# A change to a kernel

A Trainium2 kernel in raw Bass. Each change is traced through the code before it is run; then its result is given, and at the end why.

## The inputs

From the reference program:

~~~python
D_MODEL = 1024
BATCH = 1
SEQ = 2048
DEPTH = 1
HEAD_DIM = 64
ATTN_GROUPS = ((128, 1), (512, 4), (2048, 16))
N_ATTN_GROUPS = len(ATTN_GROUPS)
HEADS_PER_GROUP = 8
N_ATTN_HEADS = N_ATTN_GROUPS * HEADS_PER_GROUP
ATTN_OUT_WIDTH = HEADS_PER_GROUP * HEAD_DIM
QKV_WIDTH = 3 * N_ATTN_HEADS * HEAD_DIM
BLOCK = 128
REL_BUCKETS = 32
REL_MAX_DIST = 2048
SSM_WIDTH = D_MODEL // 2
SSM_GROUP = 16
SSM_GROUPS = SSM_WIDTH // SSM_GROUP
SSM_STATE = 64
IN_WIDTH = QKV_WIDTH + SSM_WIDTH + 2 * D_MODEL
N_EXPERTS = 32
TOP_K = 4
D_FF = D_MODEL
SWIGLU_LIMIT = 7.0
SWIGLU_ALPHA = 1.702
EPS = 1e-6
kernel_name = "hybrid_dilated_attn_s5_moe_block"
~~~

The reference program's inputs, by name, type and shape:

~~~text
x: float32 [1, 2048, 1024]
g_mix: float32 [1, 1024]
w_in: float32 [1, 1024, 7168]
q_gain: float32 [1, 3, 64]
k_gain: float32 [1, 3, 64]
rel_bias: float32 [32, 24]
ssm_a_re: float32 [1, 32, 64]
ssm_a_im: float32 [1, 32, 64]
ssm_log_dt: float32 [1, 32]
ssm_b_re: float32 [1, 32, 64, 16]
ssm_b_im: float32 [1, 32, 64, 16]
ssm_c_re: float32 [1, 32, 16, 64]
ssm_c_im: float32 [1, 32, 16, 64]
ssm_d: float32 [1, 512]
w_glu: float32 [1, 512, 512]
b_glu: float32 [1, 512]
w_attn_proj: float32 [1, 512, 1024]
w_ssm_proj: float32 [1, 512, 1024]
w_out: float32 [1, 1024, 1024]
g_ffn: float32 [1, 1024]
w_router: float32 [1, 1024, 32]
b_router: float32 [1, 32]
w_gate_up: float32 [1, 32, 1024, 2048]
b_gate_up: float32 [1, 32, 2048]
w_down: float32 [1, 32, 1024, 1024]
b_down: float32 [1, 32, 1024]
~~~

## The kernel

This version passes the check below. Parts that the changes do not touch are left out, as marked.

~~~python
# ... lines 1 to 3 stand in the diff
from concourse import mybir
ALU = mybir.AluOpType
ACT = mybir.ActivationFunctionType
AX = mybir.AxisListType
F32 = mybir.dt.float32
F32R = mybir.dt.float32r
I32 = mybir.dt.int32
U32 = mybir.dt.uint32
ds = bass.ds
P = 128
D = 1024
KD = D // P
S = 2048
NT = S // P
DH = 64
GROUPS = ((128, 1), (512, 4), (2048, 16))
HG = 8
AW = HG * DH
NFT = AW // P
QKV = 3 * len(GROUPS) * AW
EPS = 1e-6
CH = 512
NCH = S // CH
NBLK = CH // P
MASKED = 1e30
BUCKETS, MAX_DIST = 32, 2048
STEPS_W = 384
RW = DH + 2
SW = 512
SG, SC, SN = 32, 16, 64
PAIRS = SG // 2
TS = 16
NC = S // TS
NE = 32
TOPK = 4
FF = 1024
# ... lines 40 to 46 stand in the diff
SLOTS = NE * REGION + LARGE
DUMP = S + LARGE
# ... lines 49 to 54 stand in the diff
        self.nc, self.ctx, self.tag, self.taken, self.cleared = nc, ctx, tag, [], []
        ctx.callback(self.give_back)
    def sb(self, name, shape, dt=F32):
        return self.ctx.enter_context(self.nc.sbuf_tensor(f"{self.tag}_{name}", list(shape), dt))
    def ps(self, name, shape=(P, 512), dt=F32):
        return self.ctx.enter_context(self.nc.psum_tensor(f"{self.tag}_{name}", list(shape), dt))
    def sem(self, name):
        self.taken.append(self.nc.alloc_semaphore(f"{self.tag}_{name}"))
        return self.taken[-1]
    def give_back(self):
        for sem in self.cleared:
            self.nc.release_semaphore(sem)
        Tools.used = Tools.used + self.taken
    def clear_used(self, pool):
        for sem in Tools.used:
            pool.sem_clear(sem)
        self.cleared, Tools.used = Tools.used, []
    def sems(self, names):
        return [self.sem(n) for n in names.split()]
class Steps:
    def __init__(self, eng, sem, base=0):
        self.eng, self.sem, self.base, self.n = eng, sem, base, 0
    def __call__(self, ins):
        self.n += 1
        ins.then_inc(self.sem, 1)
        self.eng.wait_ge(self.sem, self.base + self.n)
def stop_until(eng, sem, value, tick):
    eng.wait_ge(sem, value)
    eng.sem_inc(tick, 1)
def on_rows(row, n):
    return row.rearrange("(a w) -> a w", a=1).to_broadcast([n, row.shape[0]])
def make_constants(nc, ident, upper, ones):
    with ExitStack() as ctx:
        t_ = Tools(nc, ctx, "cst")
# ... lines 89 to 101 left out
def project(nc, x, g_row, w_in, ident, ssm, rel_bias, onehot, prm, rho, s5_d, rows_d, rep_d, u_d, qkv_d, gate_d,
# ... lines 103 to 112 left out
    NG = len(GROUPS)
# ... lines 114 to 124 left out
    with ExitStack() as ctx:
# ... lines 126 to 144 left out
        (g_in, ss_ready, ms_ready, rms_ready, rstd_ready, h_ready, turned, hh_ready, hl_ready, wh_ready, wl_ready,
         w_free, mm, o_ready, summed, sq_ready, hss_ready, hms_ready, hrms_ready, hrstd_ready) = t_.sems(
            "g_in ss_ready ms_ready rms_ready rstd_ready h_ready turned hh_ready hl_ready wh_ready wl_ready "
            "w_free mm o_ready summed sq_ready hss_ready hms_ready hrms_ready hrstd_ready")
# ... lines 149 to 157 left out
        def place(t, at, *shape):
            n = int(np.prod(shape))
            v = t[:, at:at + n]
# ... lines 161 to 170 left out
        hot = [t[0:BUCKETS + 1, at:at + STEPS_W] for t, at in ((xt[0], 128), (xt[1], 0), (xt[1], 512))]
        rows = [t[0:HG, at:at + STEPS_W] for t, at in ((xt[2], 0), (xt[2], 512), (gb, 0))]
# ... lines 173 to 187 left out
        before = [sum(k == Q for k in kinds[:n]) for n in range(len(kinds) + 1)]
# ... lines 189 to 193 left out
        with nc.Block() as block:
            @block.gpsimd
            def _(pool):
                t_.clear_used(pool)
                go = Steps(pool, step_p)
                pool.wait_ge(turned, 2 * NT)
# ... lines 200 to 234 left out
            def _(sp):
# ... lines 236 to 242 left out
                def load_x(b):
                    if b >= XR:
                        sp.wait_ge(turned, 2 * (b - XR) + 2)
# ... lines 246 to 258 left out
                def load_maps():
                    sp.wait_ge(turned, 2 * NT)
# ... lines 261 to 345 left out
            def _(pe):
                def turn(b):
                    pe.wait_ge(h_ready, b + 1)
                    for h in range(2):
# ... lines 350 to 354 left out
                        last.then_inc(turned, 1)
# ... lines 356 to 415 left out
            def _(act):
                act.dma_start(gb[:, :], on_rows(g_row, P)).then_inc(g_in, 16)
# ... lines 418 to 429 left out
                def high(b):
                    for h in range(2):
                        act.wait_ge(turned, 2 * b + h + 1)
# ... lines 433 to 444 left out
                def leave(n):
# ... lines 446 to 454 left out
                    else:
# ... lines 456 to 461 left out
                        act.activation(ot[n % OR][:, :], po[n % OB][:, :],
                                       ACT.Sigmoid if kind == GATE else ACT.Copy).then_inc(o_ready, 1)
# ... lines 464 to 473 left out
                for m in range(NM):
                    for t in range(NT):
# ... lines 476 to 487 left out
                        if (m, t) == (MAPS, 9):
                            act.wait_ge(decay_known, 1)
                            act.activation(rho[:, :], lre, ACT.Exp, scale=float(TS)).then_inc(rho_ready, 1)
                leave(NM * NT - 1)
            @block.vector
            def _(dve):
                tt, tsc, stt = dve.tensor_tensor, dve.tensor_scalar, dve.scalar_tensor_tensor
                def mean(b):
# ... lines 496 to 499 left out
                    tt(ms[:, z], ss[:, 2 * (b % 2):2 * (b % 2) + 1], ss[:, 2 * (b % 2) + 1:2 * (b % 2) + 2],
                       ALU.add).then_inc(summed, 1)
                    dve.wait_ge(summed, b + 1)
                    tsc(ms[:, z], ms[:, z], 1.0 / D, EPS, ALU.mult, ALU.add).then_inc(ms_ready, 1)
                def normalise(b):
# ... lines 505 to 508 left out
                    if b == 0:
                        dve.wait_ge(g_in, 16)
                    stt(xt[b % XR][:, :], xt[b % XR][:, :], rstd[:, z], gb[:, :], ALU.mult, ALU.mult).then_inc(h_ready, 1)
                def low(b):
                    for h in range(2):
                        part = (slice(None), slice(4 * h, 4 * h + 4), slice(b * P, (b + 1) * P))
                        dve.wait_ge(hh_ready, 2 * b + h + 1)
                        tt(hl[part], pt[h][:, :].rearrange("p (k n) -> p k n", k=4), hh[part].bitcast(F32),
# ... lines 517 to 555 left out
                def maps():
                    t4 = vv[8:12]
# ... lines 558 to 566 left out
                    for c in (C1, C2, C3):
                        go(stt(vv[1], vv[2], -c, vv[1], ALU.mult, ALU.add))
# ... lines 569 to 575 left out
                    for k in (5, 4, 3, 2):
                        cmul(vv[4], vv[5], vv[0], vv[1], vv[2], vv[3], t4)
                        tsc(vv[2], vv[4], 1 / k, 1.0, ALU.mult, ALU.add)
                        go(tsc(vv[3], vv[5], 1 / k, None, ALU.mult))
                    cmul(vv[4], vv[5], vv[0], vv[1], vv[2], vv[3], t4)
                    for _ in range(HALVINGS):
                        stt(t4[0], vv[4], 2.0, vv[4], ALU.add, ALU.mult)
                        tt(t4[1], vv[5], vv[5], ALU.mult)
                        go(stt(t4[2], vv[4], 1.0, vv[5], ALU.add, ALU.mult))
                        tt(vv[4], t4[0], t4[1], ALU.subtract)
                        go(tsc(vv[5], t4[2], 2.0, None, ALU.mult))
                    er, ei = vv[4][:, one], vv[5][:, one]
                    s4 = [t[:, one] for t in t4]
# ... lines 589 to 624 left out
                def table(b):
# ... lines 626 to 640 left out
                    dve.sem_inc(tab_ready, 1)
# ... lines 642 to 705 left out
def s5(nc, u_d, ident, rho, s5_d, y_out, loads):
# ... lines 707 to 712 left out
    with ExitStack() as ctx:
# ... lines 714 to 733 left out
        tab_in, map_in, cpad_in, f_in, y_stored = ([t_.sem(f"{n}{z}") for z in range(2)] for n in (
            "tab_in", "map_in", "cpad_in", "f_in", "y_stored"))
# ... lines 736 to 739 left out
        with nc.Block() as block:
            @block.sync
            def _(sp):
                tokens = u_d.rearrange("(p j) c -> p j c", j=TS)
                def load_tok(f):
                    parts = 2 if f == 0 else 1
                    for part in range(parts):
                        cols = slice(f * P + part * P // parts, f * P + (part + 1) * P // parts)
                        sp.dma_start(tok[:, :, cols], tokens[:, :, cols]).then_inc(half_in if part else tok_in[f], 16)
                def load_maps(b):
# ... lines 750 to 756 left out
                    sp.dma_start(tab[b % 2][:, :, :, :], tab_d[:, :, q, :]).then_inc(tab_in[b % 2], 16)
# ... lines 758 to 767 left out
                def store(b):
                    sp.wait_ge(o_saved, 4 * (b + 1))
                    sp.dma_start(y_out[:, b, :], yT[b % 2][:, :]).then_inc(y_stored[b % 2], 16)
# ... lines 771 to 790 left out
            def _(pool):
# ... lines 792 to 797 left out
                def order_half(h, loaded, done):
                    pool.wait_ge(loaded, 16)
                    pool.tensor_copy(ust[0][:, BP * h:BP * (h + 1), :, :],
                                     tok[:, :, h * P // 2:(h + 1) * P // 2].rearrange("p j (g c) -> p g j c", c=SC)).then_inc(done, 1)
# ... lines 802 to 917 left out
            def _(dve):
                tt, stt = dve.tensor_tensor, dve.scalar_tensor_tensor
                go = Steps(dve, step_v)
                def scan(b):
# ... lines 922 to 929 left out
                    dve.wait_ge(tab_in[z], 16 * (b // 2) + 16)
# ... lines 931 to 946 left out
                    for h in range(2):
                        rows = slice(SN * h, SN * (h + 1))
                        tt(st[z][rows, h, 0, :, 1:], rt[0][rows, :, 0:n], rt[1][rows, :, 0:n], ALU.subtract)
                        last = stt(st[z][rows, h, 1, :, 1:], rt[2][rows, :, 0:n], -1.0, rt[3][rows, :, 0:n], ALU.mult,
                                   ALU.subtract)
                    go(last)
                    dve.sem_inc(st_ready, 1)
# ... lines 954 to 969 left out
def bucket_onehot():
    hot = np.zeros((BUCKETS + 1, len(GROUPS), STEPS_W), np.float32)
    exact = BUCKETS // 2
    for g, (window, dilation) in enumerate(GROUPS):
        steps = 2 * P - 1 - np.arange(STEPS_W)
        inside = (steps >= 0) & (steps <= window // dilation)
        dist = np.clip(steps, 0, None) * dilation
# ... lines 977 to 985 left out
def attention(nc, qkv_d, gains, rep_d, ident, pieces, spare, early, rows0, y_src, att_d):
    NB, PR = 6, 3
    AO = 4
# ... lines 989 to 994 left out
    with ExitStack() as ctx:
        t_ = Tools(nc, ctx, "att")
        bias = [early[:, :].rearrange("p (h s) -> p h s", h=HG)]
        bias += [t_.sb(f"bias{g}", [P, HG, 2 * P]) for g in range(1, len(GROUPS))]
# ... lines 999 to 1023 left out
        with nc.Block() as block:
            @block.sync
            def _(sp):
# ... lines 1027 to 1032 left out
                def load_bias(g):
                    sp.dma_start(bias[g][:, :, :], shifted_bias(rep_d, g)).then_inc(bias_in[g], 16)
# ... lines 1035 to 1139 left out
            def _(act):
# ... lines 1141 to 1146 left out
                def probabilities(u):
                    n, j = divmod(u, PB)
                    off = first(n)
                    for e in range(2):
# ... lines 1151 to 1154 left out
                        act.activation(pp[u % 3][:, e, off:], sc[u % 3][:, e, off:], ACT.Exp, bias=ao[n % AO][:, h, DH:DH + 1],
                                       scale=-1.0, accum_out=ao[n % AO][:, h, DH + 1:DH + 2]).then_inc(p_ready, 1)
# ... lines 1157 to 1170 left out
            def _(dve):
# ... lines 1172 to 1179 left out
                def add_bias(u):
# ... lines 1181 to 1189 left out
                    for e in range(2):
                        h = 2 * j + e
                        dve.tensor_tensor_reduce(sc[u % 3][:, e, off:], sb[u % 3][:, e, off:],
                                                 bias[blocks[n][0]][:, h, off:], 1.0, MASKED, ALU.add, ALU.min,
# ... lines 1194 to 1209 left out
def mix(nc, ident, yT_d, att_d, gate_d, weights, b_glu, w_out, spare, early, rows0, x_rows, mixed_d):
    KA = AW // P
    NO = D // P
    NG = len(GROUPS)
    COMBINE_AT, TURN_AT, SPLIT_AT = ((2, 3, 4, 5), (0, 1, 3, 4)), ((3, 4, 5, 6), (1, 3, 4, 5)), (1, 0)
    GLU_AT = {2: (0, 1), 4: (2, 3)}
    GATED_AT, LOAD_AT = (3, 5), ((2, 3, 4, 5), (1, 2, 4, 5))
    GR, MR, OB = 3, 3, 4
    with ExitStack() as ctx:
# ... lines 1219 to 1225 left out
        sg = [spare[:, z * CH:(z + 1) * CH] for z in range(2)]
# ... lines 1227 to 1230 left out
        low, den, rden = ([spare[:, at + z * HG:at + (z + 1) * HG] for z in range(2)]
                          for at in (2 * CH + 2 * HG * n for n in range(3)))
        dif, wgt, part = ([spare[:, at + z * NG * HG:at + (z + 1) * NG * HG].rearrange("p (g h) -> p g h", g=NG)
                           for z in range(2)] for at in (2 * CH + 6 * HG + 2 * NG * HG * n for n in range(3)))
        comb, (m1, m2) = ([spare[:, at + n * AW:at + (n + 1) * AW] for n in range(2)] for at in (c_at, m_at))
# ... lines 1236 to 1241 left out
        (bg_in, y_in, yh_ready, yl_ready, glu_mm, sig, gated, y2h_ready, y2l_ready, step, added,
         dif_ready, w_ready, combined, turned, ah_ready, al_ready, mm, weighed_a, weighed_b, mx_ready, wo_in) = t_.sems(
            "bg_in y_in yh_ready yl_ready glu_mm sig gated y2h_ready y2l_ready step added "
            "dif_ready w_ready combined turned ah_ready al_ready mm weighed_a weighed_b mx_ready wo_in")
        with nc.Block() as block:
            @block.sync
            def _(sp):
# ... lines 1249 to 1278 left out
                for c in range(NCH):
                    for o in range(NO):
                        t = c * NO + o
                        at = LOAD_AT[c > 0]
                        if c + 1 < NCH and o in at and NBLK * (c + 1) + at.index(o) + 2 < NT:
                            load_att(NBLK * (c + 1) + at.index(o) + 2)
# ... lines 1285 to 1288 left out
                        if c == NCH - 1 and o < 4:
                            if o == 0:
                                sp.wait_ge(y2l_ready, KA * NCH)
                                sp.wait_ge(turned, NT)
# ... lines 1293 to 1305 left out
            def _(pe):
                def turn(n):
# ... lines 1308 to 1312 left out
                    last.then_inc(turned, 1)
                def glu(c, parts):
                    z = c % 2
                    for f in parts:
                        if KA * c + f >= 2:
                            pe.wait_ge(sig, KA * c + f - 1)
# ... lines 1319 to 1358 left out
            def _(act):
# ... lines 1360 to 1366 left out
                def sigmoid(c, f):
# ... lines 1368 to 1370 left out
                    act.activation(sg[f % 2][:, :], pg[f % 2][:, :], ACT.Sigmoid, bias=bg[:, f:f + 1]).then_inc(sig, 1)
# ... lines 1372 to 1381 left out
                def save(n):
                    act.wait_ge(turned, n + 1)
# ... lines 1384 to 1429 left out
            def _(dve):
# ... lines 1431 to 1435 left out
                def gate(c, f):
                    dve.wait_ge(sig, KA * c + f + 1)
                    tt(y[:, f, :], y[:, f, :], sg[f % 2][:, :], ALU.mult).then_inc(gated, 1)
# ... lines 1439 to 1453 left out
                def combine(n):
                    z = n % 2
                    dve.wait_ge(w_ready, n + 1)
                    for g in range(NG):
                        last = tt(part[z][:, g, :], wgt[z][:, g, :], a[z][g][:, :, DH + 1], ALU.mult)
                    chain(last)
                    chain(tt(den[z][:, :], part[z][:, 0, :], part[z][:, 1, :], ALU.add))
                    chain(tt(den[z][:, :], den[z][:, :], part[z][:, 2, :], ALU.add))
                    chain(dve.reciprocal(rden[z][:, :], den[z][:, :]))
                    chain(tt(part[z][:, :, :], wgt[z][:, :, :], rden[z][:, :].unsqueeze(1).to_broadcast([P, NG, HG]),
                             ALU.mult))
                    def weighted(dst, g):
                        return tt(dst[:, :].rearrange("p (h d) -> p h d", h=HG), a[z][g][:, :, 0:DH],
                                  part[z][:, g, :].unsqueeze(2).to_broadcast([P, HG, DH]), ALU.mult)
                    weighted(m1, 0)
                    weighted(m2, 1)
                    if n >= 2:
                        dve.wait_ge(turned, n - 1)
# ... lines 1472 to 1509 left out
                for c in range(NCH):
                    more = c + 1 < NCH
                    for o in range(NO):
                        n = NBLK * (c + 1)
                        at = COMBINE_AT[c > 0]
                        if more and o in at:
                            if at.index(o) == 0 or at[at.index(o) - 1] != GATED_AT[0]:
                                compare(n + at.index(o))
                            combine(n + at.index(o))
                        if more and o == SPLIT_AT[c > 0]:
                            split_y(c + 1)
                        if more and o == GATED_AT[0]:
                            compare(n + at.index(o) + 1)
# ... lines 1523 to 1539 left out
def route(nc, x, mixed_d, w, early, g_row, w_router, b_router, ident, upper, ones, acc_d, h2_d, slots_d,
          table_d):
    with ExitStack() as ctx:
# ... lines 1543 to 1565 left out
        both, upto, before, above = (t_.sb(n, [P, NK, NE]) for n in ("both", "upto", "before", "above"))
        row, ei, nth, kind, own, later, whole, at, pair = (t_.sb(n, [P, 1]) for n in (
            "row", "ei", "nth", "kind", "own", "later", "whole", "at", "pair"))
# ... lines 1569 to 1578 left out
        (wh_ready, wl_ready, mh_ready, ml_ready, c_in, iot, mm, x1_ready, step, ms_ready, rms_ready, h2_ready, turned, h2T_ready, lg_mm, ex_in,
         ex_ready, mask_ready, rank_mm, rank_read, pay_ready, pay_free, sc_out, cnt_mm, fin, tab_out) = t_.sems(
            "wh_ready wl_ready mh_ready ml_ready c_in iot mm x1_ready step ms_ready rms_ready h2_ready turned h2T_ready lg_mm ex_in "
            "ex_ready mask_ready rank_mm rank_read pay_ready pay_free sc_out cnt_mm fin tab_out")
        rows = lambda ap, t: ap[ds(t * P, P), :]
        with nc.Block() as block:
# ... lines 1585 to 1600 left out
            def _(act):
                act.sem_inc(h2T_ready, 2)
                for z in range(2):
                    act.sem_inc(x1_out[z], 16)
                    act.sem_inc(h2_out[z], 16)
# ... lines 1606 to 1611 left out
                def save(t):
                    for h in range(2):
                        act.wait_ge(turned, 2 * t + h + 3)
# ... lines 1615 to 1618 left out
                def gates(t):
                    act.wait_ge(ex_in, t + 2)
                    act.activation(ex[:, :], v8[:, 0:TOPK], ACT.Exp, bias=nbest[:, :],
# ... lines 1622 to 1656 left out
            def _(pe):
                pe.sem_inc(lg_mm, 1)
                pe.sem_inc(turned, 2)
# ... lines 1660 to 1672 left out
                def turn(t, z):
                    pe.wait_ge(h2_ready, t + 3)
                    for h in range(2):
# ... lines 1676 to 1680 left out
                        last.then_inc(turned, 1)
                def logits(t, part=range(KD)):
                    if part[0] == 0:
                        pe.wait_ge(h2T_ready, 2 * t + 4)
                        pe.wait_ge(ex_in, t + 1)
                    for k in part:
                        pe.matmul(pl[:, 0:NE], h2T[:, k, :], wr[:, k, :], start=(k == 0), stop=False)
                    if part[-1] == KD - 1:
# ... lines 1689 to 1718 left out
            def _(pool):
                pool.sem_inc(pay_free, 2)
# ... lines 1721 to 1729 left out
                with pool.Fori(0, NT // 2) as i:
                    for z in range(2):
# ... lines 1732 to 1737 left out
                        pool.sem_inc(pay_free, 1)
            @block.vector
            def _(dve):
                tt, tsc, stt = dve.tensor_tensor, dve.tensor_scalar, dve.scalar_tensor_tensor
                dve.sem_inc(x1_ready, 4)
                dve.sem_inc(h2_ready, 2)
                dve.sem_inc(ex_in, 1)
                dve.memset(chosen[:, :], 0.0)
                FRONT, PER = 2, 13
                def normalise(t, z, i, chain, first=False):
# ... lines 1748 to 1761 left out
                    dve.wait_ge(turned, 2 * t + 2)
                    stt(h2[z][:, :], x1[z][:, :], rstd[:, :], gb[:, :], ALU.mult, ALU.mult).then_inc(h2_ready, 1)
# ... lines 1764 to 1766 left out
                def choose(t, z, chain, more=False):
                    dve.wait_ge(lg_mm, t + 2)
                    chain(dve.tensor_copy(lg[:, :], pl[:, 0:NE]))
                    dve.sem_inc(tick, 1)
                    chain(dve.max(v8[:, :], lg[:, :]))
                    dve.sem_inc(tick, 1)
# ... lines 1773 to 1789 left out
                    chain(stt(slot[:, :], idx[:, :], float(REGION), rsel[:, :], ALU.mult, ALU.add))
# ... lines 1791 to 1825 left out
                for j in range(1, REGION // LARGE):
                    chain(stt(full[:, :], cnt[:, :], 2.0 * HALF + j * LARGE, full[:, :], ALU.is_gt, ALU.add))
                chain(stt(rest[:, :], full[:, :], -float(LARGE), cnt[:, :], ALU.mult, ALU.add))
                chain(tsc(two[:, :], rest[:, :], float(LARGE), None, ALU.is_gt))
                chain(stt(over[:, :], rest[:, :], -float(HALF), two[:, :], ALU.add, ALU.mult))
# ... lines 1831 to 1847 left out
                chain(stt(own[:, :], kind[:, :], -float(NE), ei[:, :], ALU.mult, ALU.add))
# ... lines 1849 to 1853 left out
                chain(stt(at[:, :], nth[:, :], 1.0, pair[:, :], ALU.subtract, ALU.mult))
                tsc(tab_i[:, TW - 1:TW].bitcast(F32), at[:, :], float(LARGE - HALF), float(LARGE), ALU.mult, ALU.add)
# ... lines 1856 to 1860 left out
                chain(tt(full[:, :], full[:, :], rest[:, :], ALU.mult))
                chain(dve.tensor_reduce(at[:, :], full[:, :], AX.X, ALU.add))
                chain(tt(nth[:, :], nth[:, :], at[:, :], ALU.add))
                chain(stt(tab[:, 1:2], own[:, :], float(REGION), nth[:, :], ALU.mult, ALU.add))
                chain(tsc(tab[:, 1:2], tab[:, 1:2], float(NE * REGION), None, ALU.min))
                tsc(tab[:, 0:1], own[:, :], float(NE - 1), None, ALU.min)
                chain(dve.tensor_tensor_scan(tab[:, 2:2 + NK], junk[:, 0:NK], end[:, :], 1.0, ALU.mult, ALU.max))
                chain(tt(tab[:, 2:2 + NK], tab[:, 2:2 + NK], ecol[:, 0:NK], ALU.add))
                dve.tensor_copy(tab_i[:, 0:2 + NK], tab[:, 0:2 + NK]).then_inc(fin, 1)
def experts(nc, ident, w_gu, b_gu, w_down, b_down, h2_d, acc_d, slots_d, table_d):
    RAW = 4
    G3 = LARGE // P
    B6 = 2 * G3
    with ExitStack() as ctx:
        t_ = Tools(nc, ctx, "ex")
        tab = t_.sb("tab", [1, TILES * TW], I32)
        wg = [t_.sb(f"wg{r}", [P, KD, 2, P]) for r in range(RAW)]
        wd = [t_.sb(f"wd{r}", [P, D]) for r in range(RAW)]
        wgh, wgl = ([t_.sb(f"{n}{z}", [P, KD, 2, P], F32R) for z in range(2)] for n in ("wgh", "wgl"))
        wdh, wdl = ([t_.sb(f"{n}{z}", [P, D], F32R) for z in range(2)] for n in ("wdh", "wdl"))
        nxt, cur = (t_.sb(n, [P, G3, 2], I32) for n in ("nxt", "cur"))
        lim = t_.sb("lim", [P, 1], I32)
        pos, inside = (t_.sb(n, [P, G3]) for n in ("pos", "inside"))
        xg = t_.sb("xg", [P, G3, D])
        xs = t_.sb("x", [P, 2, KD, LARGE], F32R)
        xh, xl = xs[:, 0, :, :], xs[:, 1, :, :]
        bin_, bgu = (t_.sb(n, [P, 2 * NF]) for n in ("bin", "bgu"))
        bd = t_.sb("bd", [P, D])
        t1, sg, t2, t4, at = ([t_.sb(f"{n}{z}", [P, LARGE]) for z in range(2)] for n in ("t1", "sg", "t2", "t4", "at"))
        ath, atl = ([t_.sb(f"{n}{z}", [P, LARGE], F32R) for z in range(2)] for n in ("ath", "atl"))
        part = [t_.sb(f"part{j}", [P, HALF]) for j in range(2)]
        y = t_.sb("y", [P, G3, D])
        down = [t_.ps(f"d{n}") for n in range(B6)]
# ... lines 1894 to 1904 stand in the diff
            eng.wait_ge(tab_in, 16)
            return [eng.value_load(tab[0:1, 2 + k:3 + k], min_val=1 + k, max_val=2 * NE) for k in range(len(SIZES))]
        def flat(w):
            return w if len(w.shape) == 2 else w.rearrange("p k j n -> p (k j n)")
        def counts_for(b, nb):
            return 1 if b < nb - 1 else 1 + B6 - nb
        def two_halves(size):
# ... lines 1912 to 1919 stand in the diff
                def expert(i):
                    return sp.value_load(tab[0:1, ds(i * TW, 1)], min_val=0, max_val=NE - 1)
                def weights(e, f):
                    r = f % RAW
                    sp.dma_start(wg[r][:, :, :, :], w_gu[ds(e, 1), f].rearrange("o p k j n -> (o p) k j n")).then_inc(
                        wg_in[r], 16)
                    sp.dma_start(wd[r][:, :], w_down[ds(e, 1), f * P:(f + 1) * P, :].rearrange("o p n -> (o p) n")).then_inc(
                        wd_in[r], 16)
                def biases(e):
                    sp.dma_start(bin_[:, :], b_gu[ds(e, 1)].rearrange("o p n -> (o p) n")).then_inc(b_in, 16)
                sp.dma_start(tab[:, :], table_d.rearrange("a b -> (a b)").rearrange("(o n) -> o n", o=1)).then_inc(tab_in, 16)
                sp.wait_ge(tab_in, 16)
                base = sp.value_load(tab[0:1, 1:2], min_val=0, max_val=NE * REGION)
                sp.dma_start(nxt[:, :, :], slots_d[ds(base, LARGE), :].rearrange("(g p) w -> p g w", p=P)).then_inc(sl0_in, 16)
                e = expert(0)
                weights(e, 0)
                biases(e)
                n = numbers(sp)[-1]
                sp.wait_ge(g_in, 16 * G3)
                for f in range(1, RAW):
                    weights(e, f)
                with sp.Fori(0, n) as i:
                    e = expert(i)
                    for f in range(NF - RAW):
                        sp.wait_ge(wgl_ready, NF * i + f + 1)
                        sp.wait_ge(wdl_ready, NF * i + f + 1)
                        weights(e, f + RAW)
                    sp.wait_ge(y_ready, B6 * i + B6)
                    sp.dma_start(bd[:, :], b_down[ds(e, 1), :].to_broadcast([P, D])).then_inc(bd_in, 16)
                    e = expert(i + 1)
                    sp.wait_ge(b_ready, i + 1)
                    biases(e)
                    for f in range(RAW):
                        sp.wait_ge(wgl_ready, NF * i + NF - RAW + f + 1)
                        sp.wait_ge(wdl_ready, NF * i + NF - RAW + f + 1)
# ... lines 1955 to 1958 left out
                stop_until(sp, b_in, n * 16 + 16, tick)
            @block.gpsimd
            def _(pool):
                pool.sem_inc(y_free, 1)
# ... lines 1963 to 1966 left out
                def fetch(i, ng, first=False):
                    if first:
                        pool.wait_ge(sl0_in, 16)
                    else:
                        base = pool.value_load(tab[0:1, ds(i * TW + 1, 1)], min_val=0, max_val=NE * REGION)
                        pool.dma_start(nxt[:, :, :], slots_d[ds(base, LARGE), :].rearrange("(g p) w -> p g w", p=P)).then_inc(
                            sl_in, 16)
                        limit(i)
                        stop_until(pool, sl_in, 16 * i, tick)
                        stop_until(pool, turned, B6 * i, tick)
                    for g in range(ng):
                        pool.indirect_dma_start(
                            out=xg[:, g, :], out_offset=None, in_=h2_d,
                            in_offset=bass.IndirectOffsetOnAxis(ap=nxt[:, g, 0:1].bitcast(U32), axis=0)).then_inc(
                                g_in, 16 if g < ng - 1 else 16 * (1 + G3 - ng))
                def tile(i, ng):
                    stop_until(pool, g_in, 16 * G3 * i + 16 * G3, tick)
# ... lines 1984 to 1987 left out
                    pool.tensor_tensor(cur[:, :, 1].bitcast(F32), nxt[:, :, 1].bitcast(F32), inside[:, :],
                                       ALU.mult).then_inc(cur_ready, 1)
                    stop_until(pool, cur_ready, i + 1, tick)
                    fetch(i + 1, ng)
                    for g in range(ng):
                        stop_until(pool, y_scaled, G3 * i + g + 1, tick)
                        pool.indirect_dma_start(
                            out=acc_d, out_offset=bass.IndirectOffsetOnAxis(ap=cur[:, g, 0:1].bitcast(U32), axis=0),
                            in_=y[:, g, :], in_offset=None, compute_op=ALU.add).then_inc(
                                y_out, 16 if g < ng - 1 else 16 * (1 + G3 - ng))
                    pool.wait_ge(y_out, 16 * G3 * i + 16 * G3)
                    pool.sem_inc(y_free, 1)
                pool.wait_ge(pos_ready, 1)
                fetch(0, G3, True)
                limit(0)
                ends = numbers(pool)
                t_.clear_used(pool)
                for k, size in enumerate(SIZES):
                    with pool.Fori(ends[k - 1] if k else 0, ends[k]) as i:
                        tile(i, -(-size // P))
                pool.wait_ge(g_in, ends[-1] * (16 * G3) + 16 * G3)
                pool.wait_ge(lim_in, ends[-1] * 16 + 16)
            @block.tensor
            def _(pe):
                pe.sem_inc(down_mm, 1)
                ends = numbers(pe)
                def turn(i, b, nb):
                    g, h = divmod(b, 2)
                    if b >= 2:
                        pe.wait_ge(xl_ready, B6 * i + b - 1)
                    for k in range(4):
                        last = pe.transpose(gu[b % 2][:, k * P:(k + 1) * P],
                                            xg[:, g, (4 * h + k) * P:(4 * h + k + 1) * P], ident[:, :])
                    last.then_inc(turned, counts_for(b, nb))
                def gate_up(i, f, size):
                    pe.wait_ge(wgl_ready, NF * i + f + 1)
                    if f == 0:
                        pe.wait_ge(xl_ready, B6 * i + B6)
# ... lines 2026 to 2032 stand in the diff
                                          xs[:, :, k, 0:size], start=(k == 0), stop=False)
                            else:
                                for x in (xh, xl):
                                    pe.matmul(gu[j][:, 0:size], h[:, k, j, :], x[:, k, 0:size],
                                              start=(k == 0 and x is xh), stop=False)
                            last = pe.matmul(gu[j][:, 0:size], l[:, k, j, :], xh[:, k, 0:size], start=False,
                                             stop=(k == KD - 1))
                        last.then_inc(gu_mm, 1)
                def down_product(i, f, g, ng, size):
                    if g == 0:
                        pe.wait_ge(wdl_ready, NF * i + f + 1)
                        pe.wait_ge(act_ready, 2 * NF * i + 2 * f + 2)
                        if f == 0:
                            pe.wait_ge(y_ready, B6 * i + B6)
                    z = f % 2
                    for h in range(2):
                        if stacked(g, size):
                            for m, w in ((P, wdh), (P // 2, wdl)) if f == 0 else ((P // 2, wdl), (P, wdh)):
                                last = pe.matmul(down[2 * g + h][0:m, :], ath[z][:, g * P:g * P + m],
                                                 w[z][:, h * 512:(h + 1) * 512], start=(f == 0 and m == P),
                                                 stop=(f == NF - 1 and m == P))
                            continue
                        for a, w in ((ath, wdh), (ath, wdl), (atl, wdh)):
                            last = pe.matmul(down[2 * g + h][:, :], a[z][:, g * P:(g + 1) * P],
                                             w[z][:, h * 512:(h + 1) * 512], start=(f == 0 and a is ath and w is wdh),
                                             stop=(f == NF - 1 and a is atl))
                    if g == ng - 1:
                        last.then_inc(down_mm, 1)
                def tile(i, size):
                    ng = -(-size // P)
                    gate_up(i, 0, size)
                    for f in range(1, NF):
                        gate_up(i, f, size)
# ... lines 2066 to 2071 stand in the diff
                        turn(i + 1, 2 * g + 1, 2 * ng)
                        down_product(i, NF - 1, g, ng, size)
                pe.wait_ge(g_in, 16 * G3)
                for b in range(B6):
                    turn(0, b, B6)
                for k, size in enumerate(SIZES):
                    with pe.Fori(ends[k - 1] if k else 0, ends[k]) as i:
                        tile(i, size)
            @block.scalar
            def _(act):
                ends = numbers(act)
                def split_gate_up(i, f, free=None):
                    if free is not None:
                        act.wait_ge(gu_mm, free)
                    act.wait_ge(wg_in[f % RAW], 16 * (NF // RAW) * i + 16 * (f // RAW) + 16)
                    act.activation(flat(wgh[f % 2][:, :, :, :]), flat(wg[f % RAW][:, :, :, :]), ACT.Copy).then_inc(
                        wgh_ready, 1)
                def split_down(i, f, free=None):
                    if free is not None:
                        act.wait_ge(down_mm, free)
                    act.wait_ge(wd_in[f % RAW], 16 * (NF // RAW) * i + 16 * (f // RAW) + 16)
                    act.activation(wdh[f % 2][:, :], wd[f % RAW][:, :], ACT.Copy).then_inc(wdh_ready, 1)
                def save_x(i, nb):
                    for b in range(nb):
                        g, h = divmod(b, 2)
                        act.wait_ge(turned, B6 * i + b + 1)
                        act.activation(xh[:, 4 * h:4 * h + 4, g * P:(g + 1) * P],
                                       gu[b % 2][:, :].rearrange("p (k n) -> p k n", k=4),
                                       ACT.Copy).then_inc(xh_ready, counts_for(b, nb))
                def scale(i, ng):
                    act.wait_ge(cur_ready, i + 1)
                    for g in range(ng):
                        act.wait_ge(y_ready, B6 * i + B6 + (2 * g + 2 if g < ng - 1 else B6))
                        act.activation(y[:, g, :], y[:, g, :], ACT.Copy, scale=cur[:, g, 1:2].bitcast(F32)).then_inc(
                            y_scaled, 1 if g < ng - 1 else 1 + G3 - ng)
                def tile(i, size):
                    def upper_half(f, j):
                        if two_halves(size):
                            act.wait_ge(gu_mm, 2 * NF * i + 2 * f + j + 1)
                            act.activation(part[j][:, 0:size], gu[j][:, size:2 * size], ACT.Identity,
                                           bias=bgu[:, NF * j + f:NF * j + f + 1]).then_inc(part_ready, 1)
                        else:
                            act.sem_inc(part_ready, 1)
# ... lines 2115 to 2122 stand in the diff
                        di, nf = divmod(f + 2, NF)
                        split_gate_up(i + di, nf, 2 * NF * i + 2 * f + 2)
                        di, nf = divmod(f + 1, NF)
                        split_down(i + di, nf, NF * i + f + 1)
                    scale(i, -(-size // P))
                split_gate_up(0, 0)
                save_x(0, B6)
                split_down(0, 0)
                split_gate_up(0, 1)
                for k, size in enumerate(SIZES):
                    with act.Fori(ends[k - 1] if k else 0, ends[k]) as i:
                        tile(i, size)
            @block.vector
            def _(dve):
                tt, tsc, stt = dve.tensor_tensor, dve.tensor_scalar, dve.scalar_tensor_tensor
                dve.sem_inc(y_ready, B6)
                ends = numbers(dve)
                def split_gate_up(s, z, r):
                    dve.wait_ge(wgh_ready, s + 1)
                    tt(flat(wgl[z][:, :, :, :]), flat(wg[r][:, :, :, :]), flat(wgh[z][:, :, :, :]).bitcast(F32),
                       ALU.subtract).then_inc(wgl_ready, 1)
                def split_down(s, z, r):
                    dve.wait_ge(wdh_ready, s + 1)
                    tt(wdl[z][:, :], wd[r][:, :], wdh[z][:, :].bitcast(F32), ALU.subtract).then_inc(wdl_ready, 1)
                def save_x(i, nb):
                    for b in range(nb):
                        g, h = divmod(b, 2)
                        part = (slice(None), slice(4 * h, 4 * h + 4), slice(g * P, (g + 1) * P))
                        dve.wait_ge(xh_ready, B6 * i + b + 1)
                        tt(xl[part], gu[b % 2][:, :].rearrange("p (k n) -> p k n", k=4), xh[part].bitcast(F32),
                           ALU.subtract).then_inc(xl_ready, counts_for(b, nb))
                def tile(i, size):
# ... lines 2155 to 2191 stand in the diff
                        if stacked(nb // 2 - 1, size):
                            for a, b, t, c in ((0, tail, atl, 0), (tail, size, ath, P // 2)):
                                tt(t[z][:, a + c:b + c], at[z][:, a:b], ath[z][:, a:b].bitcast(F32),
                                   ALU.subtract).then_inc(act_ready, 1)
                        else:
                            tt(atl[z][:, w], at[z][:, w], ath[z][:, w].bitcast(F32), ALU.subtract).then_inc(act_ready, 2)
                        if f == NF - 1:
# ... lines 2199 to 2205 stand in the diff
                    dve.wait_ge(y_free, i + 1)
                    dve.wait_ge(down_mm, NF * i + NF + 1)
                    for b in range(nb):
                        g, h = divmod(b, 2)
                        cols = slice(h * 512, (h + 1) * 512)
                        if stacked(g, size):
                            tt(y[0:P // 2, g, cols], down[b][0:P // 2, :], bd[0:P // 2, cols], ALU.add).then_inc(lower, 1)
                        else:
                            tt(y[:, g, cols], down[b][:, :], bd[:, cols], ALU.add).then_inc(y_ready, counts_for(b, nb))
                    if stacked(nb // 2 - 1, size):
                        for b in range(nb - 2, nb):
                            g, h = divmod(b, 2)
                            cols = slice(h * 512, (h + 1) * 512)
                            dve.wait_ge(lower, 2 * i + h + 1)
                            tt(y[0:P // 2, g, cols], down[b][P // 2:P, :], y[0:P // 2, g, cols],
                               ALU.add).then_inc(y_ready, counts_for(b, nb))
                    else:
                        dve.sem_inc(lower, 2)
                split_gate_up(0, 0, 0)
                save_x(0, B6)
                split_gate_up(1, 1, 1)
                for k, size in enumerate(SIZES):
                    with dve.Fori(ends[k - 1] if k else 0, ends[k]) as i:
                        tile(i, size)
def hybrid_layer(nc, a, acc_d):
    Tools.used = []
    scratch = lambda name, shape, dt=F32: nc.dram_tensor(name, list(shape), dt, kind="Internal").ap()
    u_d = scratch("u_d", [S, SW])
    qkv_d = scratch("qkv_d", [len(GROUPS), S, 3, AW])
    gate_d = scratch("gate_d", [P, 2 * KD, S])
    att_d = scratch("att_d", [len(GROUPS), S, HG * RW])
    yT_d = scratch("yT_d", [P, SW // P, S])
    mixed_d = scratch("mixed_d", [P, KD, S])
# ... lines 2239 to 2290 left out
def kernel(x, g_mix, w_in, q_gain, k_gain, rel_bias, ssm_a_re, ssm_a_im, ssm_log_dt, ssm_b_re, ssm_b_im, ssm_c_re,
           ssm_c_im, ssm_d, w_glu, b_glu, w_attn_proj, w_ssm_proj, w_out, g_ffn, w_router, b_router, w_gate_up,
           b_gate_up, w_down, b_down):
    import concourse.bacc as bacc
    from concourse.bass_utils import run_bass_kernel_spmd
# ... lines 2296 to 2324 left out
~~~

## The check

Each version is built for the chip and then run in the instruction-level simulator with its race detector on. The run must end, and the outputs must be finite and agree with the reference within bounds. A version can fail by a data race, a semaphore race, a deadlock, NaN or inf, wrong values, a read of memory that it has not written, or a refusal by the build. The simulator fills memory that was never written with NaN and refuses most reads of bytes that still belong to an earlier tile. The race detector takes semaphore waits and drains, with what follows from them, as order. Queue order serves between TensorE's matmuls and transposes, except in the row-tile case below; on another engine it does not order a compute instruction's write after an earlier compute instruction's read, whatever the distance. It also counts as data races, when nothing orders them, two engines on one PSUM bank and 32-partition quadrant, reads included; two matmuls from different row tiles of one tiling mode into one bank and quadrant; and two Pool instructions in which different Q7 cores both read or both write the same 16 partitions, the cores being counted from each operand's start partition. A wait on an engine's compute instruction covers its earlier compute instructions. Most reads of SBUF or PSUM bytes last written under another tensor's name are refused, padding included.

## Change 1, to the kernel above

~~~diff
--- before.py
+++ after.py
@@ -1,3 +1,4 @@
+import math
 from contextlib import ExitStack
 import numpy as np
 import concourse.bass as bass
@@ -40,7 +41,6 @@
 NF = FF // P
 SIZES = (384, 336, 320, 304, 288, 272, 256, 240, 224, 208, 192, 176, 160)
 LARGE, HALF = SIZES[0], 256
-POOL_SPLIT = 0
 NK = len(SIZES)
 NGT = LARGE // P
 REGION = -(-S // LARGE) * LARGE
@@ -49,6 +49,7 @@
 TW = 3 + NK
 TILES = 2 * NE + 2
 LIMIT, ALPHA = 7.0, 1.702
+GATE_LIMIT = LIMIT / (1.0 + math.exp(-ALPHA * LIMIT))
 class Tools:
     used = []
     def __init__(self, nc, ctx, tag):
@@ -1894,11 +1895,11 @@
         gu = [t_.ps(f"g{j}") for j in range(2)]
         wg_in = [t_.sem(f"wg_in{r}") for r in range(RAW)]
         wd_in = [t_.sem(f"wd_in{r}") for r in range(RAW)]
-        (tab_in, sl0_in, b_in, bd_in, wgh_ready, wgl_ready, wdh_ready, wdl_ready, gu_mm, down_mm, gu_read, act_ready, clip, sig,
-         part_ready, summed, lower, prod, at_step, turned, xh_ready, xl_ready, sl_in, g_in, cur_ready, b_ready, y_ready, y_scaled, y_out,
+        (tab_in, sl0_in, b_in, bd_in, wgh_ready, wgl_ready, wdh_ready, wdl_ready, gu_mm, down_mm, gu_read, act_ready, gate_read, sig,
+         part_ready, lower, prod, at_step, turned, xh_ready, xl_ready, sl_in, g_in, cur_ready, b_ready, y_ready, y_scaled, y_out,
          y_free, pos_ready, lim_in, inside_ready) = t_.sems(
-            "tab_in sl0_in b_in bd_in wgh_ready wgl_ready wdh_ready wdl_ready gu_mm down_mm gu_read act_ready clip sig "
-            "part_ready summed lower prod at_step turned xh_ready xl_ready sl_in g_in cur_ready b_ready y_ready y_scaled y_out "
+            "tab_in sl0_in b_in bd_in wgh_ready wgl_ready wdh_ready wdl_ready gu_mm down_mm gu_read act_ready gate_read sig "
+            "part_ready lower prod at_step turned xh_ready xl_ready sl_in g_in cur_ready b_ready y_ready y_scaled y_out "
             "y_free pos_ready lim_in inside_ready")
         tick = t_.sem("tick")
         def numbers(eng):
@@ -1912,8 +1913,6 @@
             return 2 * size <= 512
         def stacked(g, size):
             return size - g * P <= P // 2
-        def on_pool(size):
-            return size <= POOL_SPLIT
         with nc.Block() as block:
             @block.sync
             def _(sp):
@@ -2026,7 +2025,7 @@
                     h, l = wgh[f % 2], wgl[f % 2]
                     for j in range(2):
                         if f:
-                            pe.wait_ge((clip, gu_read)[j], NF * i + f)
+                            pe.wait_ge((gate_read if two_halves(size) else sig, gu_read)[j], NF * i + f)
                         for k in range(KD):
                             if two_halves(size):
                                 pe.matmul(gu[j][:, 0:2 * size].rearrange("p (r n) -> p r n", r=2), h[:, k, j, :],
@@ -2066,6 +2065,7 @@
                         for g in range(ng):
                             down_product(i, f - 1, g, ng, size)
                     pe.wait_ge(g_in, 16 * G3 * i + 32 * G3)
+                    pe.wait_ge(gate_read if two_halves(size) else sig, NF * i + NF)
                     pe.wait_ge(gu_read, NF * i + NF)
                     for g in range(ng):
                         turn(i + 1, 2 * g, 2 * ng)
@@ -2115,8 +2115,13 @@
                     act.wait_ge(b_ready, i + 1)
                     for f in range(NF):
                         upper_half(f, 0)
-                        act.wait_ge(clip, NF * i + f + 1)
-                        act.activation(sg[f % 2][:, 0:size], t1[f % 2][:, 0:size], ACT.Sigmoid, scale=ALPHA).then_inc(sig, 1)
+                        if two_halves(size):
+                            act.wait_ge(gate_read, NF * i + f + 1)
+                            act.activation(sg[f % 2][:, 0:size], t1[f % 2][:, 0:size], ACT.Gelu_apprx_sigmoid).then_inc(sig, 1)
+                        else:
+                            act.wait_ge(gu_mm, 2 * NF * i + 2 * f + 1)
+                            act.activation(sg[f % 2][:, 0:size], gu[0][:, 0:size], ACT.Gelu_apprx_sigmoid,
+                                           bias=bgu[:, f:f + 1]).then_inc(sig, 1)
                         upper_half(f, 1)
                         if f == NF - 1:
                             save_x(i + 1, 2 * -(-size // P))
@@ -2155,37 +2160,34 @@
                     nb = 2 * -(-size // P)
                     w, tail = slice(0, size), (nb // 2 - 1) * P
                     chain = Steps(dve, at_step, 2 * NF * i)
-                    def add_clip(f, j, t, bound, done):
-                        bias = bgu[:, NF * j + f:NF * j + f + 1]
+                    def add_halves(f, j, t, done):
                         dve.wait_ge(gu_mm, 2 * NF * i + 2 * f + j + 1)
-                        if two_halves(size):
-                            dve.wait_ge(part_ready, 2 * NF * i + 2 * f + j + 1)
-                            tt(t, gu[j][:, w], part[j][:, w], ALU.add).then_inc(summed, 1)
-                            dve.wait_ge(summed, 2 * NF * i + 2 * f + j + 1)
-                            tsc(t, t, bound, None, ALU.min).then_inc(done, 1)
-                        else:
-                            dve.sem_inc(summed, 1)
-                            tsc(t, gu[j][:, w], bias, bound, ALU.add, ALU.min).then_inc(done, 1)
+                        dve.wait_ge(part_ready, 2 * NF * i + 2 * f + j + 1)
+                        tt(t, gu[j][:, w], part[j][:, w], ALU.add).then_inc(done, 1)
                     dve.wait_ge(b_in, 16 * i + 16)
                     dve.tensor_copy(bgu[:, 0:NF], bin_[:, 0:NF])
                     tsc(bgu[:, NF:], bin_[:, NF:], 1.0, None, ALU.add).then_inc(b_ready, 1)
                     dve.wait_ge(b_ready, i + 1)
                     for f in range(NF):
                         z = f % 2
-                        add_clip(f, 0, t1[z][:, w], LIMIT, clip)
                         if two_halves(size):
-                            dve.wait_ge(sig, NF * i + f + 1)
-                            tt(t4[z][:, w], t1[z][:, w], sg[z][:, w], ALU.mult).then_inc(prod, 1)
-                        add_clip(f, 1, t2[z][:, w], LIMIT + 1.0, gu_read)
-                        if f == 0 and not on_pool(size):
+                            add_halves(f, 0, t1[z][:, w], gate_read)
+                            add_halves(f, 1, t2[z][:, w], gu_read)
+                        else:
+                            dve.sem_inc(gate_read, 1)
+                            dve.wait_ge(gu_mm, 2 * NF * i + 2 * f + 2)
+                            tsc(t2[z][:, w], gu[1][:, w], bgu[:, NF + f:NF + f + 1], LIMIT + 1.0, ALU.add,
+                                ALU.min).then_inc(gu_read, 1)
+                        if f == 0:
                             split_down(NF * i, 0, 0)
+                        dve.wait_ge(gu_read, NF * i + f + 1)
                         if two_halves(size):
-                            dve.wait_ge(gu_read, NF * i + f + 1)
+                            tsc(t4[z][:, w], t2[z][:, w], LIMIT + 1.0, 1.0 - LIMIT, ALU.min, ALU.max).then_inc(prod, 1)
                         else:
-                            dve.wait_ge(sig, NF * i + f + 1)
-                            tt(t4[z][:, w], t1[z][:, w], sg[z][:, w], ALU.mult).then_inc(prod, 1)
+                            tsc(t4[z][:, w], t2[z][:, w], 1.0 - LIMIT, None, ALU.max).then_inc(prod, 1)
+                        dve.wait_ge(sig, NF * i + f + 1)
                         dve.wait_ge(prod, NF * i + f + 1)
-                        chain(stt(at[z][:, w], t2[z][:, w], 1.0 - LIMIT, t4[z][:, w], ALU.max, ALU.mult))
+                        chain(stt(at[z][:, w], sg[z][:, w], GATE_LIMIT, t4[z][:, w], ALU.min, ALU.mult))
                         if f:
                             dve.wait_ge(down_mm, NF * i + f)
                         chain(dve.tensor_copy(ath[z][:, w], at[z][:, w]))
@@ -2199,7 +2201,7 @@
                             save_x(i + 1, nb)
                             add_bias(i, nb, size)
                         split_gate_up(NF * i + f + 2, z, (f + 2) % RAW)
-                        if f < NF - 1 and not on_pool(size):
+                        if f < NF - 1:
                             split_down(NF * i + f + 1, 1 - z, (f + 1) % RAW)
                 def add_bias(i, nb, size):
                     dve.wait_ge(bd_in, 16 * i + 16)
~~~

### Trace

1. Hunks in order.
- `import math`; `POOL_SPLIT` and `on_pool` go; `GATE_LIMIT` is added.
- Semaphores: `clip` becomes `gate_read`, `summed` goes.
- PE `gate_up`: for `gu[0]` it waits on `gate_read` or `sig`.
- PE tile end: the same wait is added before `turn`.
- ACT: `Gelu_apprx_sigmoid` replaces the scaled Sigmoid, read from `t1` (two halves) or from PSUM `gu[0]` with bias `bgu`.
- DVE: `add_clip` becomes `add_halves`; `t4` now holds the clipped linear part, and `at` is min(sg, GATE_LIMIT) * t4.

2. Arithmetic. The old value was min(x,7)·sigmoid(1.702·min(x,7)) times max(min(u+1,8),-6). The new gate takes g(x)=x·sigmoid(1.702x), then its min with 7/(1+exp(-11.914)), which is g(7). Could the min cut the wrong x? For x>0, g rises, so x>7 gives g>g(7) and x<7 gives g<g(7). For negative x, g is slightly negative and far below the limit. The values agree. The linear part is cut at 8 and -6 in both branches: one `tsc` with min then max when two halves, or min at the PSUM read followed by max.

3. Does the table function exist and mean this? The Trainium skill's page on ScalarE lists a gelu_apprx_sigmoid set separate from gelu; it does not spell out the formula or the enum spelling. The 1.702 form is the usual one. This remains a small unproved point. Copy is named there as a filler of every set.

4. `gu[0]` when size is 384 (not two halves). ACT waits `gu_mm` >= 16i+2f+1, the j=0 increment. At i=0, f=0 that is 1; at f=3 it is 7; at f=7 it is 15. PE at f=1 waits `sig` >= 1 before rewriting `gu[0]`, at f=7 `sig` >= 7. Before the turns of the next tile PE waits `sig` >= 8i+8 and `gu_read` >= 8i+8. At f=0 of tile i+1, `pe.wait_ge(xl_ready, B6 * i + B6)` covers the save_x readers. ACT on `gu[0]` beside DVE on `gu[1]`, or PE writing `gu[1]`: each tile is [P,512] fp32, a full bank, so they differ.

5. `gu[0]` with size 256. ACT reads columns 256:512 into `part[0]`, incrementing `part_ready`; DVE waits for 16i+2f+1 and only then reads `gu[0]`, incrementing `gate_read`. PE waiting on `gate_read` therefore covers both readers. `gu[1]` works alike through `gu_read`. `part[0]` is rewritten at f+1 only after `gu_mm` of f+1, which followed `gate_read` of f. ACT and DVE never overlap on the bank.

6. `sg` reuse, since the wait on `clip` has left the 384 branch. ACT writes `sg[f%2]` at f while DVE's `stt` of f-2 read it. ACT's own wait at this write is only on `gu_mm`. Does that include the DVE read? PE's `gate_up(f)` opens with `pe.wait_ge(wgl_ready, NF * i + f + 1)`. That increment belongs to `split_gate_up(NF*i+(f-2)+2, ...)`, issued at the end of DVE step f-2, after `chain(stt(...))` had waited for completion. At f=2: wgl_ready 3, made at step 0. At f=0 of tile 1: wgl_ready 9, made at step 6 of tile 0, the last reader of `sg[0]`. At f=1: 10, made at step 7. The path DVE to PE to ACT holds. In the 256 branch ACT waits `gate_read`, issued after that same chain.

7. Other DVE buffers. `t1[z]`: the ACT read at f ends with `sig`, which DVE awaits at f; the rewrite comes at f+2. `t2[z]`: written, awaited by `dve.wait_ge(gu_read, NF * i + f + 1)`, read by `tsc`, which `prod` awaits. `t4[z]`: the reader `stt` is chained. `at[z]`: its last reader at f is the `atl` subtraction; the `prod` wait at f+1 and f+2 is on a later DVE instruction and covers it. `at_step` still gets two chained increments per f, matching base 2*NF*i (the stt and the ath copy).

8. `bgu` is now read by ACT in the 384 branch. The first read follows `act.wait_ge(b_ready, i + 1)`, which also covers the earlier `tensor_copy` on DVE. The overwrite at tile i+1 comes after DVE waited `sig` >= 8i+8. With two halves DVE awaited `part_ready`, and `gu_read` awaits its own reads. The column [P,1] bias and PSUM source are legal for ScalarE.

9. Semaphore counts. `gate_read` gets 8 per tile in either branch: `dve.sem_inc(gate_read, 1)` or the `tt`. SIZES descends, so bare increments all precede the instruction increments and come from one sequencer. For a 256 tile at i=3, the count starts at 24 and ACT waits 25, which only the f=0 `tt` can bring. Nobody waits on it in the other branch. `sig`, `prod` and `gu_read` get one per f from one engine each. In `experts` no surviving printed reader of `clip`, `summed` or `on_pool` is seen; some lines are left out.

10. Deadlock question, 256 tile, step f: ACT upper_half(0), DVE `tt`, `gate_read`, ACT gelu; ACT upper_half(1), DVE `tt`, `gu_read`; DVE then waits `sig`, already issued. No ring. At f=0 `split_down` waits `wdh_ready`, made by ACT in the previous tile or the prologue. Step 384: PE j=0 of f+1 needs `sig` f+1, which needs only `gu_mm` j=0 of f. Between gelus ACT waits `down_mm` 8i+f+1, with one initial increment, thus product f-1, which PE issues after gate_up(f) and before gate_up(f+1); it needs DVE step f-1, which needs no later ACT step. At f=7 ACT reaches save_x after its gelu, so PE's new wait before `turn` is satisfied and `turned` follows.

11. Weighing: no fault follows from the printed lines. The riskiest new access is ACT's write of `sg` without a direct wait on DVE, closed by `pe.wait_ge(wgl_ready, NF * i + f + 1)`; next is ACT's read of `gu[0]`, closed by the added `sig` wait before the turns. What remains is the activation's support and exact formula. The forecast is a pass.

Verdict before the run: it passes the check (chance of passing: 86 in 100).

### Result

The version passed the check. It also gave the right result on a Trainium2 chip.

## Why change 1 passed

A near version failed with a data race:

~~~text
PsumBankConflict: PSUM bank conflict (core 0): PE WRITE(ex_g0) and the earlier Activation READ(ex_g0) both use PSUM bank 6, partitions 0-31, and nothing orders them: the earlier instruction is Activation instruction #1294 and engine PE is only synchronized with Activation instructions through #1293.
Prior Instruction I-30808 : ACT Activation wait:S[ex_gu_mm]>=R[Activation_tmp_30805] out=[dt.float32@ex_sg0_set:[[384, 128], [1, 384]]] in=[dt.float32@ex_g0_set:[[512, 128], [1, 384]], dt.float32@ex_bgu_set:[[16, 128], [1, 1]], 1, 0] func=ActivationFunctionType.Gelu_apprx_sigmoid  update:S[ex_sig]++1
[cut]
~~~

From that version to this one:

~~~diff
--- before.py
+++ after.py
@@ -2026,5 +2026,5 @@
                     for j in range(2):
                         if f:
-                            pe.wait_ge((gate_read, gu_read)[j], NF * i + f)
+                            pe.wait_ge((gate_read if two_halves(size) else sig, gu_read)[j], NF * i + f)
                         for k in range(KD):
                             if two_halves(size):
@@ -2066,5 +2066,5 @@
                             down_product(i, f - 1, g, ng, size)
                     pe.wait_ge(g_in, 16 * G3 * i + 32 * G3)
-                    pe.wait_ge(gate_read, NF * i + NF)
+                    pe.wait_ge(gate_read if two_halves(size) else sig, NF * i + NF)
                     pe.wait_ge(gu_read, NF * i + NF)
                     for g in range(ng):
@@ -2123,5 +2123,4 @@
                             act.activation(sg[f % 2][:, 0:size], gu[0][:, 0:size], ACT.Gelu_apprx_sigmoid,
                                            bias=bgu[:, f:f + 1]).then_inc(sig, 1)
-                            act.sem_inc(gate_read, 1)
                         upper_half(f, 1)
                         if f == NF - 1:
@@ -2176,4 +2175,5 @@
                             add_halves(f, 1, t2[z][:, w], gu_read)
                         else:
+                            dve.sem_inc(gate_read, 1)
                             dve.wait_ge(gu_mm, 2 * NF * i + 2 * f + 2)
                             tsc(t2[z][:, w], gu[1][:, w], bgu[:, NF + f:NF + f + 1], LIMIT + 1.0, ALU.add,
~~~

The easiest place to break is the read of `gu[0]` for tiles above 256, where ACT, not DVE, is now the last reader: `act.activation(sg[f % 2][:, 0:size], gu[0][:, 0:size], ACT.Gelu_apprx_sigmoid`. PE must not rewrite that bank before the read ends. The lines that hold it are `pe.wait_ge((gate_read if two_halves(size) else sig, gu_read)[j], NF * i + f)` and the same choice before the turns. `sig` is attached to the activation by `.then_inc(sig, 1)`.

The near version waited on `gate_read`, raised by a separate `act.sem_inc(gate_read, 1)` behind the activation. The PSUM page of the Trainium skill states that a sequencer instruction waits only for dispatch of earlier ones, so its increment is no completion signal. The message agrees: `ex_g0`, bank 6, 384 columns, the earlier instruction ACT #1294, PE synchronized only through #1293, nothing ordering the two. The PE write is not printed; likely it is a `gate_up` matmul or a transpose in `turn`.

With 256 or less, the attached `gate_read` of the DVE `tt` serves, since that `tt` first waits `part_ready`. In the other branch `dve.sem_inc(gate_read, 1)` only keeps the count of 8 per tile; nothing there waits on it.

The trace in hindsight. The forecast was right. Step 4 decided it: PE waits `sig` >= 8i+f before rewriting `gu[0]`, and >= 8i+8 before the turns. It did not contrast an attached increment with a bare one, which is what the near version shows.

Step 10 is false in "which needs only `gu_mm` j=0 of f": ACT works in queue order, so for f >= 1 that gelu also stands behind the waits of step f-1, `gu_mm` 16i+2f, `down_mm` 8i+f, `wg_in` and `wd_in`. No cycle results.

Step 3 guessed the formula and the enum spelling; the result settles both within the bounds of the check. Step 9 noted that left-out lines could hide old names; the build went through.

To carry over. When the last reader of a PSUM bank moves to another engine, check that what the writer waits on covers that read: an increment attached to the read itself or to a later compute instruction of that engine, or a signal that follows from a wait on one, and not a bare `sem_inc` issued behind the read with no wait or drain between.
